# A change to a kernel

A Trainium2 kernel in Tile. Each change is traced through the code before it is run; then its result is given, and at the end why.

## The inputs

From the reference program:

~~~python
D_MODEL = 1024
BATCH = 1
SEQ = 512
DEPTH = 2
GRID_W = 64
CTX_LEN = 256
HEAD_DIM = 64
N_Q_HEADS = 8
N_KV_HEADS = 2
Q_PER_KV = N_Q_HEADS // N_KV_HEADS
ATTN_WIDTH = N_Q_HEADS * HEAD_DIM
KV_WIDTH = N_KV_HEADS * HEAD_DIM
WINDOW = 128
BLOCK = 128
ROPE_BASE = 10000.0
POOL_WINDOWS = (2, 4, 8, 16)
POOL_GROUP = 64
POOL_WIDTH = POOL_GROUP * len(POOL_WINDOWS)
CONV_WIDTH = 256
CONV_K = 31
N_BRANCH = 3
SPLIT_POOL = POOL_WIDTH
SPLIT_Q = SPLIT_POOL + ATTN_WIDTH
SPLIT_K = SPLIT_Q + KV_WIDTH
SPLIT_V = SPLIT_K + KV_WIDTH
SPLIT_CONV = SPLIT_V + 2 * CONV_WIDTH
IN_WIDTH = SPLIT_CONV + N_BRANCH * D_MODEL
D_FF = 4 * D_MODEL
ALPHA = (2 * DEPTH) ** 0.25
BETA = (8 * DEPTH) ** -0.25
LN_EPS = 1e-5
NEG = -1e30
kernel_name = "hybrid_pool_swa_conformer_deepnorm_dit"
_drawn_inputs = setup_inputs
def setup_inputs(seed: int = 0) -> dict:
    key = jax.random.key(seed)
    ks = jax.random.split(key, 32)
    f = jnp.float32
    D = D_MODEL
    def nrm(k, shape, s):
        return jax.random.normal(k, shape, f) * s
    return {
        "x": nrm(ks[0], (BATCH, SEQ, D), 1.0),
        "c": nrm(ks[1], (BATCH, D), 1.0),
        "ctx": nrm(ks[2], (BATCH, CTX_LEN, D), 1.0),
        "c_ctx": nrm(ks[3], (D,), 1.0),
        "w_mod": nrm(ks[4], (DEPTH, D, 6 * D), 0.5 * D ** -0.5),
        "b_mod": nrm(ks[5], (DEPTH, 6 * D), 0.02),
        "w_in": nrm(ks[6], (DEPTH, D, IN_WIDTH), D ** -0.5),
        "b_in": nrm(ks[7], (DEPTH, IN_WIDTH), 0.02),
        "pool_w": nrm(ks[8], (DEPTH, len(POOL_WINDOWS), POOL_GROUP, POOL_GROUP), POOL_GROUP ** -0.5),
        "pool_scale": 1.0 + nrm(ks[9], (DEPTH, POOL_WIDTH), 0.02),
        "w_pool_out": nrm(ks[10], (DEPTH, POOL_WIDTH, D), POOL_WIDTH ** -0.5),
        "attn_sink": nrm(ks[11], (DEPTH, N_Q_HEADS), 0.5),
        "w_attn_out": nrm(ks[12], (DEPTH, ATTN_WIDTH, D), ATTN_WIDTH ** -0.5),
        "conv_w": nrm(ks[13], (DEPTH, CONV_K, CONV_WIDTH), CONV_K ** -0.5),
        "conv_b": nrm(ks[14], (DEPTH, CONV_WIDTH), 0.02),
        "conv_ln_g": 1.0 + nrm(ks[15], (DEPTH, CONV_WIDTH), 0.02),
        "conv_ln_b": nrm(ks[16], (DEPTH, CONV_WIDTH), 0.02),
        "w_conv_out": nrm(ks[17], (DEPTH, CONV_WIDTH, D), CONV_WIDTH ** -0.5),
        "w_out": nrm(ks[18], (DEPTH, D, D), BETA * D ** -0.5),
        "ln1_g": 1.0 + nrm(ks[19], (DEPTH, D), 0.02),
        "ln1_b": nrm(ks[20], (DEPTH, D), 0.02),
        "w_mlp1": nrm(ks[21], (DEPTH, D, D_FF), D ** -0.5),
        "b_mlp1": nrm(ks[22], (DEPTH, D_FF), 0.02),
        "w_mlp2": nrm(ks[23], (DEPTH, D_FF, D), BETA * D_FF ** -0.5),
        "b_mlp2": nrm(ks[24], (DEPTH, D), 0.02),
        "ln2_g": 1.0 + nrm(ks[25], (DEPTH, D), 0.02),
        "ln2_b": nrm(ks[26], (DEPTH, D), 0.02),
    }
def setup_inputs(seed=0):
    import zlib
    import numpy as np
    out = dict(_drawn_inputs(seed))
    spreads = {}
    factors = {'ctx': 8.0,
     'c_ctx': 4.197,
     'b_mod': 3.352,
     'b_in': 8.0,
     'pool_scale': 8.0,
     'attn_sink': 8.0,
     'w_attn_out': 2.76,
     'conv_b': 8.0,
     'conv_ln_g': 8.0,
     'conv_ln_b': 8.0,
     'b_mlp1': 8.0,
     'b_mlp2': 8.0}
    for name, (base, spread) in spreads.items():
        noise = np.random.default_rng([zlib.crc32(name.encode()), seed]).standard_normal(out[name].shape)
        drawn = base * np.exp(spread * noise) if base else spread * noise
        out[name] = __import__('jax').numpy.asarray(drawn.astype(out[name].dtype))
    for name, factor in factors.items():
        out[name] = (out[name] * factor).astype(out[name].dtype)
    return out
~~~

## The kernel

This version passes the check below. Parts that the changes do not touch are left out, as marked.

~~~python
import heapq
from contextlib import ExitStack
import numpy as np
import concourse.bass as bass
import concourse.tile as tile
from concourse import mybir
from concourse._compat import with_exitstack
F32 = mybir.dt.float32
F32R = mybir.dt.float32r
AF = mybir.ActivationFunctionType
ALU = mybir.AluOpType
AX = mybir.AxisListType
PSUM = bass.MemoryType.PSUM
DRAM = bass.MemoryType.DRAM
P = 128
D = 1024
KD = D // P
TL, TC = 512, 256
TA = TL + TC
DEPTH = 2
NH, NKV, HD = 8, 2, 64
SCALE = HD ** -0.5
ALPHA = (2 * DEPTH) ** 0.25
EPS = 1e-5
NEG = -1e30
CK = 31
HALO = CK // 2
PADP = 8
RW = TL + 2 * PADP
RB = 5
NIN = 36
NF = 32
GRP = 4
NGRP = NF // GRP
NRING = 9
W_S0 = 0
W_S1 = 5200
W_S2 = 1800
W_S3 = 10000
W_PT = 4000
W_CN = 10000
W_PV = 1400
NEXTRA = (4, 6)
W_CHAIN = ((51000, 33000, 45000, 45000, 45000, 45000),
           (30000, 42000, 30000, 30000),
           (35000, 35000, 35000, 35000, 80000, 60000))
ON_I0 = "G"
ON_I1 = "GV"
W_MOD = 13000
NST = 3
XTB = 6
WMB = 10
E_A = 100
E_B = 30
W_Q = 0
W_F = 2000
W_PP = 2800
W_PC = 0
MODV = (0, 2)
POST = 3
TAIL = 0
TAIL3 = 3
ON_L = "GV"
ON_C = "G"
MODVC = ()
W_VAL = 9000
W_CONV0 = 134000
W_CONV1 = 90000
T_POOL, T_Q, T_K, T_V, T_A, T_B, T_G = 0, 2, 6, 7, 8, 10, 12
T_PRE = (T_A, T_B, T_A + 1, T_B + 1, T_POOL)
POOL_W = (2, 4, 8, 16)
SHUF = [(i + 16) % 32 for i in range(32)]
@with_exitstack
def backbone(ctx: ExitStack, tc: tile.TileContext, I: dict, out: bass.AP):
    nc = tc.nc
    V, S, G, T = nc.vector, nc.scalar, nc.gpsimd, nc.tensor
    cst = ctx.enter_context(tc.tile_pool(name="cst", bufs=1))
    ab = ctx.enter_context(tc.tile_pool(name="ab", bufs=1))
    dram = ctx.enter_context(tc.tile_pool(name="dram", bufs=1, space=DRAM))
    psa = ctx.enter_context(tc.tile_pool(name="psa", bufs=2, space=PSUM))
    cnt = {"n": 0}
    def uid(s):
        cnt["n"] += 1
        return f"{s}_{cnt['n']}"
    def bank(pool=None):
        return (pool or psa).tile([P, 512], F32, tag="ps", name=uid("ps"))
    def load(pool, ap, tag, **kw):
        t = pool.tile(list(ap.shape), F32, tag=tag, name=uid(tag), **kw)
        nc.sync.dma_start(out=t, in_=ap)
        return t
    ident = load(cst, I["ident"], "ident")
    idr = cst.tile([P, P], F32R, tag="idr", name="idr")
    V.tensor_copy(idr, ident)
    mhalf = cst.tile([P, 8], F32, tag="mhalf", name="mhalf")
    V.memset(mhalf, -0.5)
    unit = cst.tile([P, 2, 32], F32, tag="unit", name="unit")
# ... lines 97 to 99 left out
    sc = cst.tile([P, KD, 32], F32, tag="sc", name="sc")
    AB = [
        [ab.tile([P, KD, TA], F32R, tag=f"{n}{h}", name=f"act{n}{h}") for h in "hl"]
        for n in "ab"
    ]
    wp = ctx.enter_context(tc.tile_pool(name="wp", bufs=NRING))
    ring = {"n": 0, "lo": 0, "extra": None, "size": NRING, "on": "GGV", "early": 0}
    def raw():
        return wp.tile([P, 512], F32, tag="raw", name=uid("raw"), bufs=5)
    def weight_unit(ap):
        with tc.high_priority(ring["early"]):
            return weight_parts(ap)
    def weight_parts(ap):
        r = raw()
        nc.sync.dma_start(out=r, in_=ap)
        pool = wp if ring["n"] % ring["size"] < NRING else ring["extra"]
        ring["n"] += 1
        wh = pool.tile([P, 512], F32R, tag="wh", name=uid("wh"))
        wl = pool.tile([P, 512], F32R, tag="wl", name=uid("wl"))
        S.copy(wh, r)
        ring["lo"] += 1
        e = V if ring["on"][ring["lo"] % len(ring["on"])] == "V" else G
        e.tensor_tensor(out=wl, in0=r, in1=wh[:].bitcast(F32), op=ALU.subtract)
        return wh, wl
    def weight_a(ap):
        u = [weight_unit(ap[:, c:c + 512]) for c in range(0, ap.shape[1], 512)]
        def at(hl, k):
            return u[k // 4][hl][:, (k % 4) * P:(k % 4 + 1) * P]
        return at
    def mm_a_steps(w, x, ks, outs, w0=0, start=True, stop=True):
        for ps, sl in outs:
            for n, k in enumerate(ks):
                first, last = n == 0, n == len(ks) - 1
                for hl, xi in ((0, 0), (0, 1), (1, 0)):
                    T.matmul(ps, w(hl, w0 + n), x[xi][:, k, sl],
                             start=(start and first and hl == 0 and xi == 0),
                             stop=(stop and last and hl == 1))
                yield 3 * (sl.stop - sl.start)
    def mm_b_steps(ps, x, k0, n, tsl, w, cs=slice(0, 512)):
        for k in range(n):
            wh, wl = w[k][0][:, cs], w[k][1][:, cs]
            T.matmul(ps, x[0][:, k0 + k, tsl], wh, start=(k == 0), stop=False)
            T.matmul(ps, x[0][:, k0 + k, tsl], wl, start=False, stop=False)
            T.matmul(ps, x[1][:, k0 + k, tsl], wh, start=False, stop=(k == n - 1))
            yield 3 * (cs.stop - cs.start)
# ... lines 145 to 184 left out
    def mod_finish(i, s, c0, n, ps, row):
        q = n // 4
        if row is None:
            row = cst.tile([P, 256], F32, tag="row", name=uid("row"))
            nc.sync.dma_start(out=row, in_=I["bmod"][i, s])
        V.tensor_add(row, ps[:, :q], row)
        if s in (2, 5):
            V.tensor_scalar(out=row, in0=row, scalar1=(0.5 if s == 2 else 1.0) / ALPHA, scalar2=None,
                            op0=ALU.mult)
            d = dram.tile([2, D], F32, tag=f"g{i}{s}", name=uid("gd"))
# ... lines 195 to 197 left out
        else:
# ... lines 199 to 201 left out
            if (i, s) not in modT:
                modT[i, s] = cst.tile([P, 2, KD], F32, tag=f"mT{i % 2}{s}", name=uid("mT"))
# ... lines 204 to 209 left out
    LS, CS = slice(0, TL), slice(TL, TA)
    def split(hi, lo, src, eh, el):
        if eh is S:
            S.copy(hi, src)
        else:
            eh.tensor_copy(hi, src)
        el.tensor_tensor(out=lo, in0=src, in1=hi.bitcast(F32), op=ALU.subtract)
    def stats(pool, n):
        return pool.tile([P, n, 6], F32, tag=f"st{n}", name=uid("st"), bufs=8 if n < 4 else 1)
    def ln_finish(pool, st, eps=EPS):
        mv = pool.tile([P, 2], F32, tag="mv", name=uid("mv"), bufs=6)
        V.bn_aggr(mv, st)
        rs = pool.tile([P, 3], F32, tag="rs", name=uid("rs"), bufs=6)
        V.tensor_scalar(out=rs[:, 0:1], in0=mv[:, 1:2], scalar1=eps, scalar2=None, op0=ALU.add)
        G.tensor_tensor(out=rs[:, 1:2], in0=rs[:, 0:1], in1=mhalf[:, 0:1], op=ALU.pow)
        V.scalar_tensor_tensor(out=rs[:, 2:3], in0=mv[:, 0:1], scalar=-1.0, in1=rs[:, 1:2],
                               op0=ALU.mult, op1=ALU.mult)
        return mv[:, 0:1], rs[:, 1:2], rs[:, 2:3]
    def ln_stats(pool, xt):
        st = stats(pool, 2)
        for h in range(2):
            V.bn_stats(st[:, h, :], xt[:, h * 512:(h + 1) * 512])
        return ln_finish(pool, st)
    def normalise(h, xt, nt, ln):
        mu, rs, nmr = ln
        if h == 0:
            V.tensor_scalar(out=nt, in0=xt, scalar1=mu, scalar2=rs, op0=ALU.subtract, op1=ALU.mult)
        else:
            S.activation(nt, xt, AF.Identity, bias=nmr, scale=rs)
    def modulate(pool, h, nt, i, s, st, dst, tt, onv):
# ... lines 240 to 243 left out
        hf = pool.tile([P, 4, P], F32, tag="hf", name=uid("hf"), bufs=2)
# ... lines 245 to 255 left out
    def glu(pool, scratch, j, ps_a, ps_b, b_in, st):
        n = TL if st == 0 else TC
        sg = scratch("sgb")
        S.activation(sg[:, :n], ps_b, AF.Sigmoid, bias=b_in[:, T_B + j:T_B + j + 1])
        gl = pool.tile([P, n + 2 * HALO], F32, tag=f"gl{st}", name=uid("gl"), bufs=2)
        G.memset(gl[:, 0:HALO], 0.0)
        G.memset(gl[:, HALO + n:], 0.0)
        mid = gl[:, HALO:HALO + n]
        S.activation(mid, ps_a, AF.Identity, bias=b_in[:, T_A + j:T_A + j + 1])
        G.tensor_tensor(out=mid, in0=mid, in1=sg[:, :n], op=ALU.mult)
        return gl
    def conv(pool, psum, cvec, gls, st):
        n = TL if st == 0 else TC
        ps = psum.tile([P, 1024], F32, tag="S", name=uid("cp"))
        accs = []
        for j in range(2):
            gl, run = gls[j, st], ps[:, j * 512:j * 512 + n]
            acc = pool.tile([P, n], F32, tag=f"ca{st}", name=uid("ca"), bufs=2)
# ... lines 274 to 280 left out
    def conv_norm(pool, scratch, cvec, accs, st, dst):
        n = TL if st == 0 else TC
        base = 0 if st == 0 else TL
        for b0 in range(0, n, 256):
# ... lines 285 to 290 left out
            for q in range(2):
# ... lines 292 to 294 left out
                mu, rs, _ = ln_finish(pool, sb)
                V.tensor_scalar(out=nt[:, q * 256:(q + 1) * 256], in0=x, scalar1=mu, scalar2=rs,
                                op0=ALU.subtract, op1=ALU.mult)
            yield W_CN
            for j in range(2):
                for q in range(2):
                    c = (2 * j + q) * P
                    T.transpose(pb[:, c:c + P], nt[:, (2 * q + j) * P:(2 * q + j + 1) * P], ident)
            for j in range(2):
                g, b = cvec[:, j, 32:33], cvec[:, j, 33:34]
# ... lines 305 to 311 left out
                split(dst[0][sl], dst[1][sl], y[:, :], V, G)
            yield 2000
    def pool_branch(scratch, j, ps, b_in, inv, st, dst):
        n = TL if st == 0 else TC
        base = 0 if st == 0 else TL
        w = n + 2 * PADP
        up = scratch("up")[:, :w]
# ... lines 319 to 340 left out
        for h in range(2):
# ... lines 342 to 344 left out
            V.scalar_tensor_tensor(out=d[r, :], in0=t[r, PADP:PADP + n], scalar=1.0 / (1 << lvl),
                                   in1=up[r, PADP:PADP + n], op0=ALU.mult, op1=ALU.subtract)
            for e, c in ((0, 0), (1, n - 8)):
                V.tensor_mul(d[r, c:c + 8], t[r, PADP + c:PADP + c + 8], inv[r, j, e * 8:e * 8 + 8])
# ... lines 349 to 351 left out
    def rope(sh, qf, cs):
        V.stream_shuffle(out=sh, in_=qf[:, LS], mask=SHUF)
        G.tensor_tensor(out=sh, in0=sh, in1=cs[:, 1, :], op=ALU.mult)
        V.tensor_mul(qf[:, LS], qf[:, LS], cs[:, 0, :])
        V.tensor_add(qf[:, LS], qf[:, LS], sh)
    def softmax_pv(pp, pss, g, Pt, vtiles, negm, sums, V_, sink, dst, qsl):
        es = pp.tile([P, 4], F32, tag="es", name=uid("es"), bufs=2)
        V.tensor_add(es, negm, sink[:, 4 * g:4 * g + 4])
        S.activation(es, es, AF.Exp)
        V.tensor_add(es, es, sums)
        V.reciprocal(es, es)
        for a in range(4):
            if a == 3:
                S.mul(Pt[a], Pt[a], es[:, a:a + 1])
            else:
                V.tensor_scalar(out=Pt[a], in0=Pt[a], scalar1=es[:, a:a + 1], scalar2=None, op0=ALU.mult)
        yield W_S3
        pts = []
        def transposes(ns):
            big = pss.tile([P, 1024], F32, tag="S", name=uid("pt"))
            for n in ns:
                pt = big[:, (n % 2) * 512:(n % 2 + 1) * 512]
                for a in range(4):
                    T.transpose(pt[:, a * P:(a + 1) * P], Pt[a][:, n * P:(n + 1) * P], ident)
                pts.append(pt)
        nt = len(vtiles)
        for n in range(0, min(nt, 4), 2):
            transposes(range(n, min(n + 2, nt)))
        yield W_PT
        po = bank()
        for n, vt in enumerate(vtiles):
            if n == 2 and nt > 4:
                transposes((4,))
            ph = pp.tile([P, 512], F32R, tag="pth", name=uid("pth"), bufs=2)
            pl = pp.tile([P, 512], F32R, tag="ptl", name=uid("ptl"), bufs=2)
            S.copy(ph, pts[n])
            V.tensor_tensor(out=pl, in0=pts[n], in1=ph[:].bitcast(F32), op=ALU.subtract)
            w = V_[:, vt, g, :]
            T.matmul(po, w, ph, start=(n == 0), stop=False)
            T.matmul(po, w, pl, start=False, stop=(n == len(vtiles) - 1))
            yield W_PV
        t1 = pp.tile([64, 4, P], F32, tag="t1", name=uid("t1"), bufs=1)
        S.copy(t1, po[64:128, :].rearrange("p (a q) -> p a q", a=4))
        ot = pp.tile([P, 2, P], F32, tag="ot", name=uid("ot"), bufs=2)
        top = po[0:64, :].rearrange("p (a q) -> p a q", a=4)
        for par in range(2):
            V.tensor_add(ot[64 * par:64 * par + 64, :, :], top[:, par::2, :], t1[:, par::2, :])
        sl = (slice(None), slice(4 + 2 * g, 6 + 2 * g), qsl)
        split(dst[0][sl], dst[1][sl], ot[:, :, :], V, G)
    def attn_ctx(pp, pss, g, nb, Q, KH, KL, V_, nsink, sink, dst):
        qsl = slice(TL + nb * P, TL + (nb + 1) * P)
        s = pss.tile([P, 1024], F32, tag="S", name=uid("S"))
        for a in range(4):
            o = s[:, a * 256:(a + 1) * 256]
            T.matmul(o, Q[a][:, qsl], KH[g][:, CS], start=True, stop=False)
            T.matmul(o, Q[a][:, qsl], KL[g][:, CS], start=False, stop=True)
        negm = pp.tile([P, 4], F32, tag="ngm", name=uid("ngm"), bufs=2)
        mx = pp.tile([P, 4], F32, tag="mx", name=uid("mx"), bufs=2)
        V.tensor_reduce(out=mx, in_=s.rearrange("p (a k) -> p a k", a=4), axis=AX.X, op=ALU.max)
        V.scalar_tensor_tensor(out=negm, in0=mx, scalar=-SCALE, in1=nsink[:, 4 * g:4 * g + 4],
                               op0=ALU.mult, op1=ALU.min)
        sums = pp.tile([P, 4], F32, tag="sums", name=uid("sums"), bufs=2)
        Pt = []
        for a in range(4):
            p = pp.tile([P, 640], F32, tag="P", name=uid("P"), bufs=4)
            S.activation(p[:, :256], s[:, a * 256:(a + 1) * 256], AF.Exp, bias=negm[:, a:a + 1],
                         scale=SCALE, accum_out=sums[:, a:a + 1])
            Pt.append(p[:, :256])
        yield from softmax_pv(pp, pss, g, Pt, [4, 5], negm, sums, V_, sink, dst, qsl)
    def attn_lat(pp, pss, g, n, Q, KH, KL, V_, nsink, sink, dst, masks):
        qsl = slice(n * P, (n + 1) * P)
        t0, t1 = max(n - 1, 0), min(n + 1, 3)
        nloc = t1 - t0 + 1
        c0 = 512 - nloc * P
        nk = nloc * P + TC
        negm = pp.tile([P, 4], F32, tag="ngm", name=uid("ngm"), bufs=2)
        mx = pp.tile([P, 4], F32, tag="mx", name=uid("mx"), bufs=2)
        sums = pp.tile([P, 4], F32, tag="sums", name=uid("sums"), bufs=2)
        Pt = []
        for a in range(4):
            s = pss.tile([P, 1024], F32, tag="S", name=uid("S"))
            q = Q[a][:, qsl]
            o = s[:, c0:512]
            T.matmul(o, q, KH[g][:, t0 * P:(t1 + 1) * P], start=True, stop=False)
            T.matmul(o, q, KL[g][:, t0 * P:(t1 + 1) * P], start=False, stop=False)
            if n > 0:
                T.matmul(s[:, c0:c0 + P], idr, masks[:, 0, :], start=False, stop=(n == 3))
            if n < 3:
                T.matmul(s[:, 512 - P:512], idr, masks[:, 1, :], start=False, stop=True)
            o = s[:, 512:512 + TC]
            T.matmul(o, q, KH[g][:, CS], start=True, stop=False)
            T.matmul(o, q, KL[g][:, CS], start=False, stop=True)
            o = s[:, c0:512 + TC]
            V.tensor_reduce(out=mx[:, a:a + 1], in_=o, axis=AX.X, op=ALU.max)
            V.scalar_tensor_tensor(out=negm[:, a:a + 1], in0=mx[:, a:a + 1], scalar=-SCALE,
                                   in1=nsink[:, 4 * g + a:4 * g + a + 1], op0=ALU.mult, op1=ALU.min)
            p = pp.tile([P, 640], F32, tag="P", name=uid("P"), bufs=4)
            S.activation(p[:, :nk], o, AF.Exp, bias=negm[:, a:a + 1], scale=SCALE,
                         accum_out=sums[:, a:a + 1])
            Pt.append(p[:, :nk])
            if a < 3:
                yield (W_S0, W_S1, W_S2)[a] + (W_F if a == 1 and n == 0 else 0)
        yield from softmax_pv(pp, pss, g, Pt, list(range(t0, t1 + 1)) + [4, 5], negm, sums, V_, sink,
                              dst, qsl)
    pe = {"t": 0, "due": [], "n": 0, "pace": None, "every": 0, "next": 0}
    def tick(cols):
        pe["t"] += cols
        while pe["due"] and pe["due"][0][0] <= pe["t"]:
            drain(heapq.heappop(pe["due"])[2])
        if pe["pace"] is not None and pe["t"] >= pe["next"]:
            pe["next"] = pe["t"] + pe["every"]
            next(pe["pace"], None)
    def drain(steps):
        for cols in steps:
            tick(cols)
    def later(cols, steps):
        pe["n"] += 1
        heapq.heappush(pe["due"], (pe["t"] + cols, pe["n"], steps))
    def flush():
        while pe["due"]:
            drain(heapq.heappop(pe["due"])[2])
    def ready(left):
        while len(pe["due"]) > left:
            drain(heapq.heappop(pe["due"])[2])
    def pace(steps, every, start=0):
        pe["pace"], pe["every"], pe["next"] = steps, every, pe["t"] + start
    consts = {}
    def fetch(i):
        consts[i] = [load(cst, I[n] if n == "inv" else I[n][i], n)
                     for n in ("b_in", "cvec", "inv", "psc", "sink")]
    def w_phase(i, A, B, has_ctx, pre, todo):
        outs_all = [(0, LS), (1, CS)] if has_ctx else [(0, LS)]
        LC = [sl for _, sl in outs_all]
        W = TA if has_ctx else TL
        with ExitStack() as ph:
            sm = ph.enter_context(tc.tile_pool(name=f"smW{i}", bufs=1, reuse_waits="tile"))
            if not i:
                fetch(0)
            b_in, cvec, inv, psc, sink = consts.pop(i)
            nsink = sm.tile([P, NH], F32, tag="nsink", name=uid("nsink"))
            V.tensor_scalar(out=nsink, in0=sink, scalar1=-1.0, scalar2=None, op0=ALU.mult)
            bg = sm.tile([P, 3 * KD], F32, tag="bg", name=uid("bg"))
            V.tensor_scalar(out=bg, in0=b_in[:, T_G:], scalar1=0.5, scalar2=None, op0=ALU.mult)
            mg = ph.enter_context(tc.tile_pool(name=f"mg{i}", bufs=4, reuse_waits="tile"))
            sgd = [dram.tile([P, W], F32, tag=f"sg{i}{m}", name=uid("sgd")) for m in range(KD)]
            mfd = [dram.tile([P, W], F32, tag=f"mf{i}{m}", name=uid("mfd")) for m in range(KD)]
            mix = ph.enter_context(ExitStack())
            kv = mix.enter_context(tc.tile_pool(name=f"kv{i}", bufs=1, reuse_waits="tile"))
            t12 = mix.enter_context(ExitStack())
            cp = t12.enter_context(tc.tile_pool(name=f"cp{i}", bufs=1, side="right", reuse_waits="tile"))
            def scratch(name):
                return cp.tile([P, RW], F32, tag="t", name=uid(name), bufs=RB)
# ... lines 504 to 508 left out
            psg = ph.enter_context(tc.tile_pool(name=f"psg{i}", bufs=2, space=PSUM, reuse_waits="tile"))
            pss = mix.enter_context(tc.tile_pool(name=f"pss{i}", bufs=2, space=PSUM, reuse_waits="tile"))
            if todo:
                pace((x for s in todo for x in mod_steps(i, s, 0, D, lambda: mg.tile(
                    [P, W], F32, tag="sg", name=uid("wm"))[:, :512])), 10000, 20000)
            def proj(t, sls):
                w = weight_a(I["win"][i, t])
                o = [(bank(psg)[:, :sl.stop - sl.start], sl) for sl in sls]
                drain(mm_a_steps(w, A, range(KD), o))
                return [x[0] for x in o]
            def gate_steps(m, b, w2=None, ks=()):
                t = KD * b + m
                w = weight_a(I["win"][i, T_G + t])
                g = mg.tile([P, W], F32, tag="sg", name=uid("sg"))
                for _, sl in outs_all:
                    ps = bank(psg)[:, :sl.stop - sl.start]
                    yield from mm_a_steps(w, A, range(KD), [(ps, sl)])
                    S.activation(g[:, sl], ps, AF.Tanh, bias=bg[:, t:t + 1], scale=0.5)
                    if w2:
                        yield from branch_steps(w2, ks, ks[0], g, [(0, sl)], psa)
                return g
            def branch_steps(w, ks, w0, g, outs, pool):
                assert ks[0] in mixed
                for _, sl in outs:
                    ps = bank(pool)[:, :sl.stop - sl.start]
                    yield from mm_a_steps(w, B, ks, [(ps, sl)], w0)
                    V.scalar_tensor_tensor(out=g[:, sl], in0=g[:, sl], scalar=1.0, in1=ps,
                                           op0=ALU.add, op1=ALU.mult)
# ... lines 537 to 550 left out
            other = gated_steps()
            def cover(cols):
                while cols > 0:
                    c = next(other, None)
                    if c is None:
                        return
                    tick(c)
                    cols -= c
            cs = load(kv, I["cs"], "cs")
            masks = kv.tile([P, 2, P], F32R, tag="masks", name=uid("masks"))
            KH = [kv.tile([P, TA], F32R, tag=f"kh{g}", name=uid("kh")) for g in range(NKV)]
            KL = [kv.tile([P, TA], F32R, tag=f"kl{g}", name=uid("kl")) for g in range(NKV)]
            V_ = kv.tile([P, 6, NKV, P], F32R, tag="V", name=uid("V"))
            def evac(ps, t):
                qf = kv.tile([P, TA], F32, tag="qf", name=uid("qf"))
                for st, p_ in enumerate(ps):
                    sl = (LS, CS)[st]
                    S.activation(qf[:, sl], p_, AF.Identity, bias=b_in[:, t:t + 1])
                return qf
            def query(Q, g, jj, temp):
                t = T_Q + 2 * g + jj
                qf = evac(proj(t, LC), t)
                rope(temp, qf, cs)
                for par in range(2):
                    r = slice(64 * par, 64 * par + 64)
                    ro = slice(64 - 64 * par, 128 - 64 * par)
                    q = Q[2 * jj + par]
                    V.tensor_copy(q[r, :W], qf[r, :W])
                    V.tensor_tensor(out=q[ro, :W], in0=qf[r, :W], in1=q[r, :W].bitcast(F32),
                                    op=ALU.subtract)
            mraw = scratch("mraw")[:, :2 * P]
            nc.sync.dma_start(out=mraw, in_=I["masks"])
            V.tensor_copy(masks, mraw.rearrange("p (m k) -> p m k", m=2))
            if has_ctx:
                for j in range(2):
                    pa, pb = (proj(t + j, [CS])[0] for t in (T_A, T_B))
# ... lines 587 to 591 left out
            def values():
                pt = pss.tile([P, 1024], F32, tag="S", name=uid("vt"))
                for t in range(6):
                    T.transpose(pt[:, t * P:(t + 1) * P], vf[:, t * P:(t + 1) * P], ident)
                src = pt[:, :6 * P].rearrange("p (t g d) -> p t g d", t=6, g=NKV)
                for g in range(NKV):
                    for t in (slice(0, 4), slice(4, 6)):
                        vh, vl = (V_[:, t, g, c:c + 64] for c in (0, 64))
                        S.copy(vh, src[:, t, g, :])
                        V.tensor_tensor(out=vl, in0=src[:, t, g, :], in1=vh.bitcast(F32), op=ALU.subtract)
                yield 0
            later(W_VAL, values())
            kf = evac(proj(T_K, [LS, CS]), T_K)
            rope(scratch("rt")[:, :TL], kf, cs)
            for g in range(NKV):
                r = slice(64 * g, 64 * g + 64)
                V.tensor_copy(KH[g][r, :], kf[r, :])
                S.copy(KH[g][64 - 64 * g:128 - 64 * g, :], kf[r, :])
                for r2 in (0, 64):
                    V.tensor_tensor(out=KL[g][r2:r2 + 64, :], in0=kf[r, :],
                                    in1=KH[g][r, :].bitcast(F32), op=ALU.subtract)
            Q = [kv.tile([P, W], F32R, tag=f"q{a}", name=uid("q")) for a in range(4)]
            query(Q, 0, 0, scratch("rt")[:, :TL])
            pu = proj(T_POOL + 1, LC)
            for st in range(len(pu)):
                pool_branch(scratch, 1, pu[st], b_in, inv, st, B)
            query(Q, 0, 1, scratch("rt")[:, :TL])
            def pool_products():
                for j in range(2):
                    pw = scratch("pw")[:, :P]
                    nc.sync.dma_start(out=pw, in_=I["poolw"][i, j])
                    pwh = cp.tile([P, P], F32R, tag="pwh", name=uid("pwh"))
                    pwl = cp.tile([P, P], F32R, tag="pwl", name=uid("pwl"))
                    split(pwh[:, :], pwl[:, :], pw, V, G)
                    yield W_PP
                    for st, sl in outs_all:
                        n = TL if st == 0 else TC
                        ps = bank()[:, :n]
                        x = (B[0][:, 4 + j, sl], B[1][:, 4 + j, sl])
                        T.matmul(ps, pwh, x[0], start=True, stop=False)
                        T.matmul(ps, pwh, x[1], start=False, stop=False)
                        T.matmul(ps, pwl, x[0], start=False, stop=True)
                        y = scratch("py")
                        S.activation(y[:, :n], ps, AF.Identity, scale=psc[:, j:j + 1])
                        split(B[0][:, j, sl], B[1][:, j, sl], y[:, :n], V, G)
                        yield W_PP
            accs = {st: conv(cp, pss, cvec, gls, st) for st, _ in outs_all}
            cover((W_CONV0 if has_ctx else W_CONV1) - W_PC)
            for wait in pool_products():
                cover(wait)
            mixed.add(0)
            cover(W_PC)
            flush()
            for st, _ in outs_all:
                for wait in conv_norm(cp, scratch, cvec, accs[st], st, B):
                    cover(wait)
            mixed.add(2)
            t12.close()
            pp = mix.enter_context(tc.tile_pool(name=f"pp{i}", bufs=1, side="right", reuse_waits="tile"))
            def blocks(g):
                for n in range(4):
                    yield from attn_lat(pp, pss, g, n, Q, KH, KL, V_, nsink, sink, B, masks)
                    if has_ctx and n % 2:
                        yield from attn_ctx(pp, pss, g, n // 2, Q, KH, KL, V_, nsink, sink, B)
            for g in range(NKV):
                if g:
                    Q = [kv.tile([P, W], F32R, tag=f"q{a}", name=uid("q")) for a in range(4)]
                    for jj in range(2):
                        query(Q, g, jj, pp.tile([P, TL], F32, tag="rt", name=uid("rt"), bufs=1))
                        cover(W_Q)
                for wait in blocks(g):
                    cover(wait)
            drain(other)
            mixed.add(4)
            mix.close()
            pace(None, 0)
            ring["on"] = "GV"
            fin = ph.enter_context(tc.tile_pool(name=f"fin{i}", bufs=3, reuse_waits="tile"))
            if todo:
                pace((x for s in (3, 4) for x in mod_steps(i, s, 0, D, lambda: fin.tile(
                    [P, D], F32, tag="wm", name=uid("wm"), bufs=4))), 7000)
            for m in range(KD):
                w = weight_a(I["wbr"][i, m][:, 4 * P:8 * P])
                g = fin.tile([P, W], F32, tag="g", name=uid("fg"))
                nc.sync.dma_start(out=g, in_=sgd[m])
                d = fin.tile([P, W], F32, tag="d", name=uid("fd"))
                nc.sync.dma_start(out=d, in_=mfd[m])
                drain(branch_steps(w, (4, 5, 6, 7), 0, g, outs_all, psg))
                V.tensor_add(d, d, g)
                split(A[0][:, m, :W], A[1][:, m, :W], d[:, :], S, G)
            if todo:
                for _ in pe["pace"]:
                    pass
            pace(None, 0)
    xres = {}
    def m_phase(i, A, B, has_ctx, last, todo):
        NT = 6 if has_ctx else 4
        ph = ExitStack()
        psp = ExitStack()
        wx = ph.enter_context(tc.tile_pool(name=f"wx{i}", bufs=NEXTRA[not has_ctx], reuse_waits="tile"))
        sm = ph.enter_context(tc.tile_pool(name=f"smM{i}", bufs=1, reuse_waits="tile"))
        bcp = ph.enter_context(tc.tile_pool(name=f"bc{i}", bufs=4, side="right", reuse_waits="tile"))
        psb = psp.enter_context(tc.tile_pool(name=f"psbM{i}", bufs=5, space=PSUM, reuse_waits="tile"))
        psm = psp.enter_context(tc.tile_pool(name=f"psmM{i}", bufs=1, space=PSUM, reuse_waits="tile"))
        ring.update(extra=wx, size=NRING + NEXTRA[not has_ctx], n=0)
        ws = [weight_unit(I["wout"][i, 0, k]) for k in range(KD)]
        b1 = load(sm, I["b1"][i], "b1")
        def bcast(ap, name):
            t = bcp.tile([P, D], F32, tag="bc", name=uid(name))
            nc.sync.dma_start(out=t, in_=ap.partition_broadcast(P))
            return t
        def rows(tag):
            return [sm.tile([P, D], F32, tag="R", name=uid(tag), bufs=NT) for _ in range(NT)]
        def temp(name):
            return sm.tile([P, 512], F32, tag="t5", name=uid(name), bufs=4)
        def half(src, h):
            t = temp("xh")
            nc.sync.dma_start(out=t, in_=src[:, h * 512:(h + 1) * 512])
            return t
        def post(y, st, lng, lnb, mode=POST):
            mu, rs, nmr = ln_finish(sm, st, EPS / ALPHA ** 2)
            for h in range(2):
                yh, hs = y[:, h * 512:h * 512 + 512], slice(h * 512, h * 512 + 512)
                if (mode >> h) & 1:
                    V.scalar_tensor_tensor(out=yh, in0=yh, scalar=mu, in1=lng[:, hs],
                                           op0=ALU.subtract, op1=ALU.mult)
                    V.scalar_tensor_tensor(out=yh, in0=yh, scalar=rs, in1=lnb[:, hs],
                                           op0=ALU.mult, op1=ALU.add)
                else:
                    S.activation(yh, yh, AF.Identity, bias=nmr, scale=rs)
                    V.tensor_mul(yh, yh, lng[:, hs])
                    G.tensor_tensor(out=yh, in0=yh, in1=lnb[:, hs], op=ALU.add)
        def norm_mod(y, li, s, tt, wait):
            ln = ln_stats(sm, y)
            for h in range(2):
# ... lines 727 to 729 left out
            def transposes():
                for h in range(2):
                    with tc.high_priority(tc.cur_priority - p0):
                        modulate(sm, h, y[:, h * 512:(h + 1) * 512], li, s, tt // 4, B, tt,
                                 MODVC if s == 0 else MODV)
                    yield 1024
            later(wait, transposes())
        gb = [bcast(grow[i, 2][st], "g1") for st in range(2 if has_ctx else 1)]
        lng, lnb = bcast(I["ln1_g"][i], "lng"), bcast(I["ln1_b"][i], "lnb")
        R = rows("R")
        sts = [stats(sm, 2) for _ in range(NT)]
        x1d = [dram.tile([P, D], F32, tag=f"x1_{i}_{tt}", name=uid("x1d")) for tt in range(NT)]
# ... lines 742 to 765 left out
        def hidden(ps, sl, ft, k):
            n = sl.stop - sl.start
            r = temp("hr")[:, :n]
            S.activation(r, ps, AF.Relu, bias=b1[:, ft:ft + 1])
            S.activation(r, r, AF.Square)
            split(A[0][:, k, sl], A[1][:, k, sl], r, V, V)
        def mlp1(ft, sls, w=None):
            w = w or weight_a(I["w1"][i, ft])
            for sl in sls:
                ps = bank(psb)[:, :sl.stop - sl.start]
                drain(mm_a_steps(w, B, range(KD), [(ps, sl)]))
                hidden(ps, sl, ft, ft % (2 * GRP))
        def mlp2(g, ws, tts, hs=(0, 1), outer=False):
            order = [(h, tt) for tt in tts for h in hs] if outer else [(h, tt) for h in hs for tt in tts]
            for h, tt in order:
# ... lines 781 to 815 left out
                if tt < 4:
                    xres[tt] = dram.tile([P, D], F32, tag=f"x2_{i}_{tt}", name=uid("x2d"))
# ... lines 818 to 835 left out
        if todo:
            pace((x for a in todo for x in mod_sums_steps(*a, lambda: bcp.tile(
# ... lines 838 to 886 left out
    A, B = AB
# ... lines 888 to 890 left out
    with tc.manual_schedule(engines={mybir.EngineType.PE}):
        psp = ExitStack()
        psb = psp.enter_context(tc.tile_pool(name="psb", bufs=5, space=PSUM, reuse_waits="tile"))
        with tc.tile_pool(name="init", bufs=1, reuse_waits="tile") as ip, \
                tc.tile_pool(name="psi", bufs=1, space=PSUM, reuse_waits="tile") as psi:
# ... lines 896 to 898 left out
            nT = ip.tile([P, KD, TA], F32, tag="nT", name="nT")
            xts = []
            for tt in range(6):
                xts.append(ip.tile([P, D], F32, tag="xt", name=uid("xt"), bufs=6))
                nc.sync.dma_start(out=xts[tt], in_=xres[tt])
            brow = load(ip, I["bmod0"], "brow")
            def mods(c):
                pm = bank(psi)
                for n, s in enumerate((1, 0)):
                    yield from mod_steps(0, s, c * 512, 512, lambda: ip.tile(
                        [P, 512], F32, tag="wm", name=uid("wm"), bufs=WMB), ps=pm[:, n * 256:n * 256 + 256],
                        row=brow[:, 2 * s + c, :])
            def scale_shift(ks, st, sl, e):
                for k in ks:
                    sh, scl = modT[0, 0][:, st, k:k + 1], modT[0, 1][:, st, k:k + 1]
                    S.activation(A[0][:, k, sl], nT[:, k, sl], AF.Identity, bias=sh, scale=scl)
                    V.tensor_scalar(out=nT[:, k, sl], in0=nT[:, k, sl], scalar1=scl, scalar2=sh,
                                    op0=ALU.mult, op1=ALU.add)
                    e.tensor_tensor(out=A[1][:, k, sl], in0=nT[:, k, sl], in1=A[0][:, k, sl].bitcast(F32),
                                    op=ALU.subtract)
# ... lines 919 to 938 left out
            for c in range(2):
# ... lines 940 to 950 left out
                for p in parts:
                    next(p, None)
                for _ in steps:
                    pass
            scale_shift(range(KD), 1, CS, G)
        pre = {"ps": pres, "close": psp.close}
        for i in range(DEPTH):
            last = i == DEPTH - 1
            w_phase(i, A, B, not last, pre, () if i else (2,))
            todo = [] if last else [(i, 5)] + [(i + 1, s) for s in range(6)]
            pre = m_phase(i, A, B, not last, last, todo)
            A, B = B, A
def _pack(inp):
    f = np.float32
    a = {k: np.asarray(v) for k, v in inp.items()}
    o = {"x": a["x"][0], "ctx": a["ctx"][0]}
    cT = np.zeros((P, KD, 32), f)
# ... lines 968 to 977 left out
    def cols(w, n):
        return w.reshape(DEPTH, KD, P, n, P).transpose(0, 3, 2, 1, 4).reshape(DEPTH, n, P, KD * P)
    o["win"] = cols(a["w_in"], NIN)
    o["b_in"] = a["b_in"].reshape(DEPTH, NIN, P).transpose(0, 2, 1)
# ... lines 982 to 988 left out
    o["wbr"] = cols(br, KD)
    o["sink"] = np.repeat(a["attn_sink"][:, None, :], P, axis=1)
    cv = np.zeros((DEPTH, P, 2, 34), f)
    cv[..., 0:CK] = a["conv_w"].reshape(DEPTH, CK, 2, P).transpose(0, 3, 2, 1)
    for n, k in enumerate(("conv_b", "conv_ln_g", "conv_ln_b")):
        cv[..., CK + n] = a[k].reshape(DEPTH, 2, P).transpose(0, 2, 1)
    o["cvec"] = cv
# ... lines 996 to 1002 left out
    o["ident"] = np.eye(P, dtype=f)
    t = np.arange(TL)
    inv = (f(10000.0) ** (-np.arange(16, dtype=f) / f(16))).astype(f)
    p = np.arange(P) % HD
# ... lines 1007 to 1011 left out
    q, k = np.arange(P)[:, None], np.arange(P)[None]
    o["masks"] = np.concatenate([np.where(k >= q, 0, NEG), np.where(k <= q, 0, NEG)], axis=1).astype(f)
    iv = np.zeros((P, 2, 16), f)
    for g, w in enumerate(POOL_W):
        tt = np.arange(8)
        left = tt + w // 2 - np.maximum(tt - w // 2, 0)
        n = 64
        tr = n - 8 + tt
        right = np.minimum(tr + w // 2, n) - (tr - w // 2)
        iv[64 * (g % 2):64 * (g % 2) + 64, g // 2] = np.concatenate([1.0 / left, 1.0 / right])
    o["inv"] = iv
    return {k: np.ascontiguousarray(v, dtype=v.dtype) for k, v in o.items()}
def kernel(**inputs):
    import concourse.bacc as bacc
    from concourse.bass_utils import run_bass_kernel_spmd
    arrays = {f"in_{k}": v for k, v in _pack(inputs).items()}
    nc = bacc.Bacc("TRN2", target_bir_lowering=False, num_devices=1, dynamic_dma_scratch_size=1024)
    I = {
        k[3:]: nc.dram_tensor(k, v.shape, mybir.dt.from_np(v.dtype), kind="ExternalInput").ap()
        for k, v in arrays.items()
    }
    out = nc.dram_tensor("out_0", (TL, D), F32, kind="ExternalOutput").ap()
    with tile.TileContext(nc) as tc:
        backbone(tc, I, out)
    r = run_bass_kernel_spmd(nc, [arrays], core_ids=[0])
    return np.asarray(r.results[0]["out_0"]).reshape(1, TL, D)
~~~

## The check

Each version is built for the chip and then run in the instruction-level simulator with its race detector on. The run must end, and the outputs must be finite and agree with the reference within bounds. A version can fail by a data race, a semaphore race, a deadlock, NaN or inf, wrong values, a read of memory that it has not written, or a refusal by the build. The simulator fills memory that was never written with NaN and refuses most reads of bytes that still belong to an earlier tile. Tile gives a tile its slot at its first write; tiles of one tag take their slots in the order in which the code first writes them, while other ready work may be reordered; a deadlock over slots is found when the kernel is built.

## Change 1, to the kernel above

~~~diff
--- before.py
+++ after.py
@@ -32,14 +32,12 @@
 NF = 32
 GRP = 4
 NGRP = NF // GRP
-NRING = 9
-W_S0 = 0
-W_S1 = 5200
-W_S2 = 1800
-W_S3 = 10000
-W_PT = 4000
+NRING = 8
+W_S = 3500
+W_S3 = 12000
+W_PT = 5000
 W_CN = 10000
-W_PV = 1400
+W_PV = 1800
 NEXTRA = (4, 6)
 W_CHAIN = ((51000, 33000, 45000, 45000, 45000, 45000),
            (30000, 42000, 30000, 30000),
@@ -52,8 +50,6 @@
 WMB = 10
 E_A = 100
 E_B = 30
-W_Q = 0
-W_F = 2000
 W_PP = 2800
 W_PC = 0
 MODV = (0, 2)
@@ -365,7 +361,7 @@
                 S.mul(Pt[a], Pt[a], es[:, a:a + 1])
             else:
                 V.tensor_scalar(out=Pt[a], in0=Pt[a], scalar1=es[:, a:a + 1], scalar2=None, op0=ALU.mult)
-        yield W_S3
+        yield 0, W_S3
         pts = []
         def transposes(ns):
             big = pss.tile([P, 1024], F32, tag="S", name=uid("pt"))
@@ -375,13 +371,12 @@
                     T.transpose(pt[:, a * P:(a + 1) * P], Pt[a][:, n * P:(n + 1) * P], ident)
                 pts.append(pt)
         nt = len(vtiles)
-        for n in range(0, min(nt, 4), 2):
-            transposes(range(n, min(n + 2, nt)))
-        yield W_PT
-        po = bank()
+        po = None
         for n, vt in enumerate(vtiles):
-            if n == 2 and nt > 4:
-                transposes((4,))
+            if n % 2 == 0:
+                transposes(range(n, min(n + 2, nt)))
+                yield 8 * P * min(2, nt - n), W_PT
+            po = po or bank()
             ph = pp.tile([P, 512], F32R, tag="pth", name=uid("pth"), bufs=2)
             pl = pp.tile([P, 512], F32R, tag="ptl", name=uid("ptl"), bufs=2)
             S.copy(ph, pts[n])
@@ -389,7 +384,7 @@
             w = V_[:, vt, g, :]
             T.matmul(po, w, ph, start=(n == 0), stop=False)
             T.matmul(po, w, pl, start=False, stop=(n == len(vtiles) - 1))
-            yield W_PV
+            yield 1024, W_PV
         t1 = pp.tile([64, 4, P], F32, tag="t1", name=uid("t1"), bufs=1)
         S.copy(t1, po[64:128, :].rearrange("p (a q) -> p a q", a=4))
         ot = pp.tile([P, 2, P], F32, tag="ot", name=uid("ot"), bufs=2)
@@ -405,18 +400,19 @@
             o = s[:, a * 256:(a + 1) * 256]
             T.matmul(o, Q[a][:, qsl], KH[g][:, CS], start=True, stop=False)
             T.matmul(o, Q[a][:, qsl], KL[g][:, CS], start=False, stop=True)
-        negm = pp.tile([P, 4], F32, tag="ngm", name=uid("ngm"), bufs=2)
-        mx = pp.tile([P, 4], F32, tag="mx", name=uid("mx"), bufs=2)
+        negm = pp.tile([P, 4], F32, tag="ngm", name=uid("ngm"), bufs=3)
+        mx = pp.tile([P, 4], F32, tag="mx", name=uid("mx"), bufs=3)
         V.tensor_reduce(out=mx, in_=s.rearrange("p (a k) -> p a k", a=4), axis=AX.X, op=ALU.max)
         V.scalar_tensor_tensor(out=negm, in0=mx, scalar=-SCALE, in1=nsink[:, 4 * g:4 * g + 4],
                                op0=ALU.mult, op1=ALU.min)
-        sums = pp.tile([P, 4], F32, tag="sums", name=uid("sums"), bufs=2)
+        sums = pp.tile([P, 4], F32, tag="sums", name=uid("sums"), bufs=3)
         Pt = []
         for a in range(4):
-            p = pp.tile([P, 640], F32, tag="P", name=uid("P"), bufs=4)
+            p = pp.tile([P, 640], F32, tag="P", name=uid("P"), bufs=8)
             S.activation(p[:, :256], s[:, a * 256:(a + 1) * 256], AF.Exp, bias=negm[:, a:a + 1],
                          scale=SCALE, accum_out=sums[:, a:a + 1])
             Pt.append(p[:, :256])
+        yield None
         yield from softmax_pv(pp, pss, g, Pt, [4, 5], negm, sums, V_, sink, dst, qsl)
     def attn_lat(pp, pss, g, n, Q, KH, KL, V_, nsink, sink, dst, masks):
         qsl = slice(n * P, (n + 1) * P)
@@ -424,9 +420,9 @@
         nloc = t1 - t0 + 1
         c0 = 512 - nloc * P
         nk = nloc * P + TC
-        negm = pp.tile([P, 4], F32, tag="ngm", name=uid("ngm"), bufs=2)
-        mx = pp.tile([P, 4], F32, tag="mx", name=uid("mx"), bufs=2)
-        sums = pp.tile([P, 4], F32, tag="sums", name=uid("sums"), bufs=2)
+        negm = pp.tile([P, 4], F32, tag="ngm", name=uid("ngm"), bufs=3)
+        mx = pp.tile([P, 4], F32, tag="mx", name=uid("mx"), bufs=3)
+        sums = pp.tile([P, 4], F32, tag="sums", name=uid("sums"), bufs=3)
         Pt = []
         for a in range(4):
             s = pss.tile([P, 1024], F32, tag="S", name=uid("S"))
@@ -445,12 +441,12 @@
             V.tensor_reduce(out=mx[:, a:a + 1], in_=o, axis=AX.X, op=ALU.max)
             V.scalar_tensor_tensor(out=negm[:, a:a + 1], in0=mx[:, a:a + 1], scalar=-SCALE,
                                    in1=nsink[:, 4 * g + a:4 * g + a + 1], op0=ALU.mult, op1=ALU.min)
-            p = pp.tile([P, 640], F32, tag="P", name=uid("P"), bufs=4)
+            p = pp.tile([P, 640], F32, tag="P", name=uid("P"), bufs=8)
             S.activation(p[:, :nk], o, AF.Exp, bias=negm[:, a:a + 1], scale=SCALE,
                          accum_out=sums[:, a:a + 1])
             Pt.append(p[:, :nk])
-            if a < 3:
-                yield (W_S0, W_S1, W_S2)[a] + (W_F if a == 1 and n == 0 else 0)
+            yield 2 * nk + 2 * P, W_S
+        yield None
         yield from softmax_pv(pp, pss, g, Pt, list(range(t0, t1 + 1)) + [4, 5], negm, sums, V_, sink,
                               dst, qsl)
     pe = {"t": 0, "due": [], "n": 0, "pace": None, "every": 0, "next": 0}
@@ -648,19 +644,46 @@
             mixed.add(2)
             t12.close()
             pp = mix.enter_context(tc.tile_pool(name=f"pp{i}", bufs=1, side="right", reuse_waits="tile"))
-            def blocks(g):
-                for n in range(4):
-                    yield from attn_lat(pp, pss, g, n, Q, KH, KL, V_, nsink, sink, B, masks)
-                    if has_ctx and n % 2:
-                        yield from attn_ctx(pp, pss, g, n // 2, Q, KH, KL, V_, nsink, sink, B)
-            for g in range(NKV):
-                if g:
-                    Q = [kv.tile([P, W], F32R, tag=f"q{a}", name=uid("q")) for a in range(4)]
-                    for jj in range(2):
-                        query(Q, g, jj, pp.tile([P, TL], F32, tag="rt", name=uid("rt"), bufs=1))
-                        cover(W_Q)
-                for wait in blocks(g):
-                    cover(wait)
+            def items():
+                for g in range(NKV):
+                    if g:
+                        Q[:] = [kv.tile([P, W], F32R, tag=f"q{a}", name=uid("q")) for a in range(4)]
+                        for jj in range(2):
+                            query(Q, g, jj, pp.tile([P, TL], F32, tag="rt", name=uid("rt"), bufs=1))
+                    for n in range(4):
+                        yield attn_lat(pp, pss, g, n, Q, KH, KL, V_, nsink, sink, B, masks)
+                        if has_ctx and n % 2:
+                            yield attn_ctx(pp, pss, g, n // 2, Q, KH, KL, V_, nsink, sink, B)
+            queue, flight = items(), {"n": 0, "scores": False, "busy": False}
+            def launch():
+                while flight["n"] < 2 and not flight["scores"] and not flight["busy"]:
+                    flight["busy"] = True
+                    x = next(queue, None)
+                    flight["busy"] = False
+                    if x is None:
+                        return
+                    flight["n"] += 1
+                    flight["scores"] = True
+                    later(0, block_steps(x))
+            def block_steps(x):
+                r = next(x, 0)
+                if r is None:
+                    flight["scores"] = False
+                    later(0, block_steps(x))
+                    launch()
+                elif r == 0:
+                    flight["n"] -= 1
+                    launch()
+                else:
+                    yield r[0]
+                    later(r[1], block_steps(x))
+            launch()
+            while pe["due"]:
+                c = next(other, None)
+                if c is None:
+                    drain(heapq.heappop(pe["due"])[2])
+                else:
+                    tick(c)
             drain(other)
             mixed.add(4)
             mix.close()
~~~

### Trace

1. The diff, hunk by hunk.
- Constants: `NRING` 9 → 8 (`wp` tags `wh`, `wl`, and the ring size in `m_phase`); `W_S` replaces `W_S0..2`; `W_S3` 12000, `W_PT` 5000, `W_PV` 1800; `W_Q` and `W_F` go.
- `softmax_pv`: yields become pairs; transposes now come two at a time inside the PV loop (pss tag `S`); `po` is taken at the first PV step (psa tag `ps`).
- `attn_ctx`, `attn_lat`: `ngm`, `mx`, `sums` 2 → 3 slots, `P` 4 → 8; `yield None` marks the end of the scores.
- `w_phase`: `blocks(g)` and its `cover` loop give way to `items`, `launch`, `block_steps` and a loop over `pe["due"]`, with two blocks in flight.

2. Names and control flow. Does `r == 0` misfire on a pair such as `(0, W_S3)`? A tuple is not equal to 0; only the default of `next(x, 0)` is. Can a generator be re-entered? From the first `launch()` on, `other` is advanced only by the main loop and the final `drain(other)`, not by `tick`. `queue` runs `query`, whose `drain` ticks and may resume a block that calls `launch`; `not flight["busy"]` stops that. After the query the outer `while` re-tests the counts. Closed.

3. `Q[:] = [...]` changes the list in place while g=0 blocks are unfinished. Could a g=0 block read a g=1 query? Within a block, scores are the only readers of `Q`, and `launch` asks the queue for more only with `flight["scores"]` False. The last g=0 block has therefore emitted all its scores. `q{a}` has one slot, whose old readers are already emitted. Closed.

4. SBUF pools of the blocks. `P`: two blocks × 4 = 8 slots, and a third launch needs `flight["n"] < 2`. `ngm`, `mx`, `sums`: at most 2 live of 3. `es`, `pth`, `ptl`, `t1`, `ot` are written and used up between two yields, so interleaving leaves none half-used. Growth: `P` adds 4 × 2560 = 10240 bytes and the three small tags 48; the ring gives back 4096. The total cannot be formed, since pools and pack shapes are partly left out.

5. pss tag `S`, 2 slots of two banks. A score tile is written and fully read in one step of a lat block. A transposed `big` stays open across yields, one per block: n=0 and n=1 are both emitted before the n=2 transposes. So live tiles in code order are at most 2: one `big` plus one score tile, or two `big`. With slots taken from the free pool, this closes.

6. psg, 2 slots. `query` inside `launch` may run while `gate_steps` is suspended with one psg bank. `proj` takes bank 0, then bank 1. Bank 0 is freed by its own evacuation `S.activation(qf[:, sl], p_, ...)`, which does not need bank 1, so bank 1 can follow. Closed.

7. psa: `psa = ... bufs=2`, one tag `ps`. Users during attention: `po = po or bank()` in each block, and `yield from branch_steps(w2, ks, ks[0], g, [(0, sl)], psa)` in `other`. PSUM is full: psa 2 + psg 2 + pss 2×2 = 8 banks. Before the change one block was open, so one `po` plus one branch bank made 2. Now two `po` may be open. Can they be, and with a branch bank as the third?

8. Timeline in columns; each wait includes the yielded work and roughly 700 of overshoot. Set t=0 where lat0 (X) yields None; lat1 (Y) is launched.
- X: `W_S3` → 12700, transposes, first PV about 20450, PV1 23950, transposes 27450, PV2 35200, PV3 38700, end about 42200.
- Y: four score steps of 1536+3500 → None about 23000; transposes 35700; `po` first written about 43450. Its 5 vtiles take PV0, PV1, transposes at 50450, PV2 58200, PV3 61700, transposes 65200, PV4 71900, end about 75400.
- X's end launches ctx0 (Z) at 42200. Its scores have no wait before None, so transposes come about 54900, first PV about 62650, end about 69650.
So Y's and Z's `po` are both open from about 62650 to 69650. X's and Y's miss each other only narrowly.

9. More overlaps. lat2, launched about 69650, opens `po` about 113000 and holds it to about 145000. lat3, launched at lat2's None about 92650, opens its own about 136000. That is another overlap of about 9000. The pattern returns for g=1, and lat blocks overlap again in layer 1. No guard limits open `po` tiles: `flight` counts blocks and scores only.

10. Does `other` reach a branch in such a window? The main loop runs `next(other, None)` then `tick(c)` as long as `pe["due"]` holds block steps. One latent-plus-context gate with `w2` spends 12288 columns on the gate, then a branch, then 6144, then a branch. With two k tiles the branches last 3072 and 1536. A window leaves several thousand columns of `other`, so each hits a branch with about even odds, and there are around half a dozen windows. `gated_steps` is left out, so which gates carry `w2` at each moment is not printed; the pool and conv rows are mixed just before attention (`mixed.add(0)`, `mixed.add(2)`), which makes such gates available then.

11. What follows if three are open? The PE runs in code order under `manual_schedule(engines={mybir.EngineType.PE})`. Suppose Y and Z hold both psa slots and the first branch matmul needs one. A slot is freed after `S.copy(t1, po[64:128, ...])` and the adds, which need a later PV matmul of that block, or at least work emitted after the branch. When both still have PV matmuls to come, these sit behind the waiting branch matmul on the PE queue, and neither slot can be freed. In the other order, a suspended branch with a matmul still to come and one `po` hold the slots; the second block's first PV matmul waits for either, and both need later PE work. That is a cycle over slots, found at build.

12. Correction to step 11: if one block's last PV matmul is already emitted, only its `t1` and `ot` evacuation remains. Those are ScalarE and VectorE work that can run ahead, so the slot comes free. The dangerous window ends at the last PV matmul: Z's at about 66150, so 3500 rather than 7000. For lat2 against lat3 it is about 136000 to 141500. The odds per window shrink, but several remain.

13. Remaining places. PV accumulates in separate psa banks for the two blocks, so `start=True` of one cannot clear the other's bits; the Trainium skill gives the cleared region as one 2 KiB bank across the quadrants written. Output rows `dst` differ by `g` and `qsl`. The final `drain(other)` and `mixed.add(4)` come after every block, since `pe["due"]` is empty and the queue exhausted. The ring of 8 covers gate, branch and query units; `mlp2` is partly left out.

14. Weighing: values and ordering hold up. The one resource not enlarged for two blocks in flight is psa: two `po` accumulators plus the branch bank need three slots of two. Whether a branch falls in a window depends on column counts partly hidden, but the windows are several. The forecast is a slot deadlock when the kernel is built; the lesser risk is SBUF space from the larger `P`.

Verdict before the run: it deadlocks (chance of passing: 27 in 100).

### Result

The version was refused by the build.

~~~text
ValueError: Not enough space for pool "pp0" with 34.34375 kb per partition, max_allocated=0 in MemoryType.SB. There was 30.3125 kb per partition left
  Pool allocated at kernel.py:646
  line 1058, in kernel: backbone(tc, I, out)
~~~

## Trying a fix

Pool "pp0" asks for 34.34375 kb per partition with 30.3125 kb left. Its tiles are all printed: eight P tiles of 2560 bytes; two `pth` and two `ptl` of 2048; `t1` 2048; two `ot` of 1024; `rt` 2048; eleven small tiles, 32 bytes each after padding. That makes 35168 bytes, which is the message's figure. The line `tag="P"` with `bufs=8` sets it off, adding 10240; `NRING = 8` returns only 4096. At least 4128 bytes must go. P needs all eight slots for two blocks, whereas `pth` and `ptl` are consumed within one step: single slots return 4096. Two slots of `ngm` and `mx` return 64. Separately, steps 7 to 12 give psa three claimants; taking branch banks from psg leaves its two slots to `po`.

~~~diff
--- before.py
+++ after.py
@@ -378,6 +378,6 @@
                 yield 8 * P * min(2, nt - n), W_PT
             po = po or bank()
-            ph = pp.tile([P, 512], F32R, tag="pth", name=uid("pth"), bufs=2)
-            pl = pp.tile([P, 512], F32R, tag="ptl", name=uid("ptl"), bufs=2)
+            ph = pp.tile([P, 512], F32R, tag="pth", name=uid("pth"), bufs=1)
+            pl = pp.tile([P, 512], F32R, tag="ptl", name=uid("ptl"), bufs=1)
             S.copy(ph, pts[n])
             V.tensor_tensor(out=pl, in0=pts[n], in1=ph[:].bitcast(F32), op=ALU.subtract)
@@ -401,6 +401,6 @@
             T.matmul(o, Q[a][:, qsl], KH[g][:, CS], start=True, stop=False)
             T.matmul(o, Q[a][:, qsl], KL[g][:, CS], start=False, stop=True)
-        negm = pp.tile([P, 4], F32, tag="ngm", name=uid("ngm"), bufs=3)
-        mx = pp.tile([P, 4], F32, tag="mx", name=uid("mx"), bufs=3)
+        negm = pp.tile([P, 4], F32, tag="ngm", name=uid("ngm"), bufs=2)
+        mx = pp.tile([P, 4], F32, tag="mx", name=uid("mx"), bufs=2)
         V.tensor_reduce(out=mx, in_=s.rearrange("p (a k) -> p a k", a=4), axis=AX.X, op=ALU.max)
         V.scalar_tensor_tensor(out=negm, in0=mx, scalar=-SCALE, in1=nsink[:, 4 * g:4 * g + 4],
@@ -421,6 +421,6 @@
         c0 = 512 - nloc * P
         nk = nloc * P + TC
-        negm = pp.tile([P, 4], F32, tag="ngm", name=uid("ngm"), bufs=3)
-        mx = pp.tile([P, 4], F32, tag="mx", name=uid("mx"), bufs=3)
+        negm = pp.tile([P, 4], F32, tag="ngm", name=uid("ngm"), bufs=2)
+        mx = pp.tile([P, 4], F32, tag="mx", name=uid("mx"), bufs=2)
         sums = pp.tile([P, 4], F32, tag="sums", name=uid("sums"), bufs=3)
         Pt = []
@@ -527,5 +527,5 @@
                 assert ks[0] in mixed
                 for _, sl in outs:
-                    ps = bank(pool)[:, :sl.stop - sl.start]
+                    ps = bank(psg)[:, :sl.stop - sl.start]
                     yield from mm_a_steps(w, B, ks, [(ps, sl)], w0)
                     V.scalar_tensor_tensor(out=g[:, sl], in0=g[:, sl], scalar=1.0, in1=ps,
~~~

The pool falls by 4160 bytes to 31008, or 30.28125 kb, under the 30.3125 kb left. Each single `pth` or `ptl` slot waits only for matmuls emitted earlier, so no cycle arises. At most two `po` tiles now claim psa; a suspended branch holds one psg bank, as a suspended gate already could during `query`. What remains is the smaller weight ring in `m_phase` and the left-out lines, where a slot cycle could still show. Chance of passing: 72 in 100.

The patched version passed the check.

The run confirms that the smaller pool fits; the patched version was not run on a chip. The patch cures the shortage and keeps two blocks in flight. It gives up double buffering of `pth` and `ptl`. No run tested the psg hunk alone: that a branch claims psa there rests on the left-out `gated_steps`. "Waits only for matmuls" is false of `pth`: `in1=ph[:].bitcast(F32)` reads it on VectorE too. "At most two `po` tiles now claim psa" also rests on left-out lines: in layer 0 `pace` runs `mod_steps` without `ps`, and the lines that choose its bank are not printed.

## Why change 1 failed

The rule that decides is that a pool must fit in what remains of each partition. The message applies it, and the Trainium skill's SBUF page gives 224 KiB per partition. The passing kernel was protected by `bufs=4` on `P`: its pool needed 24832 bytes, and with a ring of nine 26944 were left, so 2112 were spare.

On a chip. The build refuses this version, so no program exists and nothing reaches a chip.

The trace in hindsight. Step 4 went wrong. It found the growth and what the ring gives back, then stopped at "The total cannot be formed". The total of `pp` could be formed, and so could an upper bound on its room. For layer 0, `AB` takes 98304, `wp` 43008, `mg` 12288 and the printed `kv` tags 38912 (`cs` read from its use in `rope`): 192512. The printed `ident`, `idr`, `mhalf`, `unit` and `sc` add 2336, and `nsink` and `bg` 128. Of 229376 bytes at most 34400 remain, less than the pool needs before any hidden tile. Step 4's 48 bytes for the small tiles are 96 with padding.

Steps 7 to 12 forecast a slot deadlock over two open `po` tiles and a branch bank. The build stopped earlier, and the patched version takes branch banks from psg, so no run shows whether that deadlock was there. Step 9's "lat blocks overlap again in layer 1" does not follow from the waits it uses: without ctx blocks, lat2's and lat3's `po` meet at most after lat2's last PV matmul, and no other pair overlaps. Step 14 ranked space below it, wrongly. Its "one resource not enlarged" is also too narrow: the slots of `pss`, `es`, `pth`, `ptl`, `t1` and `ot` are unchanged by the change too, and the resource that ran out was the partition itself.

To carry over. When a change enlarges a pool, even if it shrinks another, add the printed pools open at that point against the partition size. A lower bound that already overflows settles the case despite lines left out.
